# A change to a kernel

A Trainium2 kernel in raw Bass. Each change is traced through the code before it is run; then its result is given, and at the end why.

## The inputs

From the reference program:

~~~python
D_MODEL = 1024
BATCH = 1
SEQ = 256
DEPTH = 2
D_FF = 2816
GDN_HEADS = 4
GDN_HEAD_DIM = 128
GDN_CONV = 4
GDN_CHUNK = 64
GDN_KEY = GDN_HEADS * GDN_HEAD_DIM
GDN_VAL = GDN_HEADS * GDN_HEAD_DIM
SC_GROUPS = 4
SC_CHANNELS = 512
SC_CONV = 3
HYB_IN = 2 * GDN_KEY + 2 * GDN_VAL + 2 * GDN_HEADS + 3 * SC_CHANNELS
HYB_MIX = GDN_VAL + SC_CHANNELS
SWA_HEADS = 16
SWA_KV_HEADS = 4
SWA_HEAD_DIM = 64
SWA_WINDOW = 128
SWA_QKV = (SWA_HEADS + 2 * SWA_KV_HEADS) * SWA_HEAD_DIM
SWA_OUT = SWA_HEADS * SWA_HEAD_DIM
ROPE_THETA = 10000.0
RMS_EPS = 1e-6
L2_EPS = 1e-6
kernel_name = "hybrid_gdn_shortconv_swa_macaron"
_drawn_inputs = setup_inputs
def setup_inputs(seed: int = 0) -> dict:
    key = jax.random.key(seed)
    ks = iter(jax.random.split(key, 40))
    f32 = jnp.float32
    def nrm(shape, scale):
        return scale * jax.random.normal(next(ks), shape, f32)
    ne, no = (DEPTH + 1) // 2, DEPTH // 2
    D, F = D_MODEL, D_FF
    x = nrm((BATCH, SEQ, D), 1.0)
    ffn1_norm = 1.0 + nrm((DEPTH, D), 0.02)
    ffn1_w_gate = nrm((DEPTH, D, F), D ** -0.5)
    ffn1_w_up = nrm((DEPTH, D, F), D ** -0.5)
    ffn1_w_down = nrm((DEPTH, F, D), F ** -0.5)
    mix_norm = 1.0 + nrm((DEPTH, D), 0.02)
    ffn2_norm = 1.0 + nrm((DEPTH, D), 0.02)
    ffn2_w_gate = nrm((DEPTH, D, F), D ** -0.5)
    ffn2_w_up = nrm((DEPTH, D, F), D ** -0.5)
    ffn2_w_down = nrm((DEPTH, F, D), F ** -0.5)
    hyb_w_in = nrm((ne, D, HYB_IN), D ** -0.5)
    gdn_conv_w = nrm((ne, GDN_CONV, 2 * GDN_KEY + GDN_VAL), GDN_CONV ** -0.5)
    gdn_a_log = jnp.log(jax.random.uniform(next(ks), (ne, GDN_HEADS), f32, 1.0, 16.0))
    dt = jnp.exp(jax.random.uniform(next(ks), (ne, GDN_HEADS), f32, math.log(1e-3), math.log(1e-1)))
    gdn_dt_bias = dt + jnp.log(-jnp.expm1(-dt))
    gdn_out_norm = 1.0 + nrm((ne, GDN_HEAD_DIM), 0.02)
    sc_conv_w = nrm((ne, SC_CONV, SC_CHANNELS), SC_CONV ** -0.5)
    hyb_w_out = nrm((ne, HYB_MIX, D), HYB_MIX ** -0.5)
    swa_w_qkv = nrm((no, D, SWA_QKV), D ** -0.5)
    swa_b_qkv = nrm((no, SWA_QKV), 0.02)
    swa_sinks = nrm((no, SWA_HEADS), 0.5)
    swa_w_o = nrm((no, SWA_OUT, D), SWA_OUT ** -0.5)
    swa_b_o = nrm((no, D), 0.02)
    final_norm = 1.0 + nrm((D,), 0.02)
    return {"x": x,
            "ffn1_norm": ffn1_norm, "ffn1_w_gate": ffn1_w_gate, "ffn1_w_up": ffn1_w_up, "ffn1_w_down": ffn1_w_down,
            "mix_norm": mix_norm,
            "ffn2_norm": ffn2_norm, "ffn2_w_gate": ffn2_w_gate, "ffn2_w_up": ffn2_w_up, "ffn2_w_down": ffn2_w_down,
            "hyb_w_in": hyb_w_in, "gdn_conv_w": gdn_conv_w, "gdn_a_log": gdn_a_log, "gdn_dt_bias": gdn_dt_bias,
            "gdn_out_norm": gdn_out_norm, "sc_conv_w": sc_conv_w, "hyb_w_out": hyb_w_out,
            "swa_w_qkv": swa_w_qkv, "swa_b_qkv": swa_b_qkv, "swa_sinks": swa_sinks, "swa_w_o": swa_w_o,
            "swa_b_o": swa_b_o, "final_norm": final_norm}
def setup_inputs(seed=0):
    import zlib
    import numpy as np
    out = dict(_drawn_inputs(seed))
    spreads = {}
    factors = {'ffn1_norm': 4.058,
     'ffn2_norm': 6.202,
     'gdn_out_norm': 28.078,
     'swa_b_qkv': 28.816,
     'swa_sinks': 64.0,
     'swa_b_o': 30.112,
     'final_norm': 7.978,
     'swa_w_qkv': 4.078,
     'swa_w_o': 3.971}
    for name, (base, spread) in spreads.items():
        noise = np.random.default_rng([zlib.crc32(name.encode()), seed]).standard_normal(out[name].shape)
        drawn = base * np.exp(spread * noise) if base else spread * noise
        out[name] = __import__('jax').numpy.asarray(drawn.astype(out[name].dtype))
    for name, factor in factors.items():
        out[name] = (out[name] * factor).astype(out[name].dtype)
    return out
~~~

## The kernel

This version passes the check below. Parts that the changes do not touch are left out, as marked.

~~~python
from contextlib import ExitStack
from itertools import count
import concourse.bass as bass
from concourse import mybir
ALU = mybir.AluOpType
ACT = mybir.ActivationFunctionType
F32 = mybir.dt.float32
F32R = mybir.dt.float32r
AX = mybir.AxisListType
P = 128
RING = 3
CW = 256
# ... lines 13 to 47 left out
def trunk(nc, t, out):
    SEQ, D = t["x"].shape[1:]
# ... lines 50 to 52 left out
    TB = SEQ // P
# ... lines 54 to 68 left out
    with ExitStack() as ctx:
        def sb(name, shape, dt=F32):
            return ctx.enter_context(nc.sbuf_tensor(name, shape, dt))
        def sem(name):
            return ctx.enter_context(nc.semaphore(name))
# ... lines 74 to 78 left out
        ones = sb("ones", [P, P])
# ... lines 80 to 84 left out
        sinks = sb("swa_sink_cols", [P, 16])
# ... lines 86 to 104 left out
        silu = sb("silu", [P, 2 * SEQ])
# ... lines 106 to 115 left out
        work = sb("work", [P, 16 * 1024])
        rstd_half = work[:, 15 * 1024:15 * 1024 + SEQ]
        vec_rows = work[0:NVEC, 14 * 1024:14 * 1024 + P]
        bank = [ctx.enter_context(nc.psum_tensor(f"bank{n}", [P, 512], F32)) for n in range(8)]
        GATE, UP, ACC, AUX, AUX2 = bank[0], bank[1], bank[2:6], bank[6], bank[7]
# ... lines 121 to 167 left out
        vector_step = sem("vector_step")
        steps = count(1)
# ... lines 170 to 209 left out
        state_added = sem("state_added")
        state_ready = sem("state_ready")
        state_read = sem("state_read")
        rhs_ready = sem("rhs_ready")
        o_ready = sem("o_ready")
        o_squared = sem("o_squared")
        o_summed = sem("o_summed")
        o_scaled = sem("o_scaled")
        o_rooted = sem("o_rooted")
        o_diagonal = sem("o_diagonal")
        o_rows_ready = sem("o_rows_ready")
        z_silu = sem("z_silu")
        o_gate_done = sem("o_gate_done")
        o_final = sem("o_final")
        o_hi_ready = sem("o_hi_ready")
        o_split = sem("o_split")
        sc_conv_done = sem("sc_conv_done")
        conv_gated = sem("conv_gated")
        conv_hi_ready = sem("conv_hi_ready")
        conv_split = sem("conv_split")
        conv_done = {x: sem(f"conv_{x}_done") for x in "kqv"}
        swa_evacuated = sem("swa_evacuated")
        k_padded = sem("k_padded")
        k_rotated = sem("k_rotated")
        q_rotated = sem("q_rotated")
        k_transposed = sem("k_transposed")
        k_copied = sem("k_copied")
        q_transposed = sem("q_transposed")
        q_copied = sem("q_copied")
        scores_ready = sem("scores_ready")
        scores_read = sem("scores_read")
        max_ready = sem("max_ready")
# ... lines 242 to 247 stand in the diff
        o_transposed = sem("o_transposed")
        o_hi_done = sem("o_hi_done")
        o_lo_done = sem("o_lo_done")
        def load_table(func):
            k = next(spares)
            nc.scalar.activation(spare[:, k:k + 1], ones[:, 0:1], func)
        def number(ch):
            return ch[0] + RING * ch[1]
        def slot(ch):
            return ch[0] % RING
        def load(sp, ch, src, check=True):
            if check:
                sp.wait_ge(lo_split, number(ch) - RING + 1)
            n = src.shape[1]
            sp.dma_start(raw[:, slot(ch), :].rearrange("p (a b) -> p a b", a=n), src) \
              .then_inc(w_loaded[slot(ch)], 16)
        def split_hi(act_e, ch, check=True):
            act_e.wait_ge(w_loaded[slot(ch)], 16 * (ch[0] // RING + 1 + ch[1]))
            if check:
                act_e.wait_ge(w_used, number(ch) - RING + 1)
            nc.scalar.activation(w_hi[slot(ch)][:], raw[:, slot(ch), :], ACT.Copy).then_inc(hi_split, 1)
        def first_split(act_e, half):
            act_e.wait_ge((first_half_loaded, w_loaded[0])[half], 16)
            cols = slice(half * 1024, (half + 1) * 1024)
            nc.scalar.activation(w_hi[0][:, cols], raw[:, 0, cols], ACT.Copy) \
              .then_inc((first_half_split, hi_split)[half], 1)
        def split_lo(dve, ch):
            dve.wait_ge(hi_split, number(ch) + 1)
            nc.vector.tensor_tensor(w_lo[slot(ch)][:], raw[:, slot(ch), :], w_hi[slot(ch)][:].bitcast(F32),
                                    ALU.subtract).then_inc(lo_split, 1)
        def first_lo(dve, half):
            dve.wait_ge((first_half_split, hi_split)[half], 1)
            cols = slice(half * 1024, (half + 1) * 1024)
            nc.vector.tensor_tensor(w_lo[0][:, cols], raw[:, 0, cols], w_hi[0][:, cols].bitcast(F32),
                                    ALU.subtract).then_inc((first_lo_half, lo_split)[half], 1)
        def split_lo_half(dve, ch, part, by_rows=False, half_done=None):
# ... lines 284 to 289 left out
            nc.vector.tensor_tensor(half(w_lo[slot(ch)][:]), half(raw[:, slot(ch), :]),
                                    half(w_hi[slot(ch)][:].bitcast(F32)), ALU.subtract) \
# ... lines 292 to 301 left out
        def column_chunk(pe, ch, dst, m_hi, m_lo, pairs_ready=None, between=None, early=None):
            def step(kt, ft, start, stop, part=None):
                return product(dst[:, ft * SEQ:(ft + 1) * SEQ], slot(ch),
# ... lines 305 to 366 left out
        def first_norm_vector(dve):
            for j in range(PAIRS):
                dve.wait_ge(h_hi_ready, j + 1)
                for kt in (2 * j, 2 * j + 1):
                    g = norm_column(0) + kt
                    i = nc.vector.scalar_tensor_tensor(out=h_lo[kt],
                                                       in0=ACC[j][:, (kt % 2) * SEQ:(kt % 2 + 1) * SEQ],
                                                       scalar=vecT[:, g:g + 1], in1=h_hi[kt].bitcast(F32),
                                                       op0=ALU.mult, op1=ALU.subtract)
# ... lines 376 to 378 left out
        def norm_scalar(act_e, n, before_pair=None, before_last_square=None):
# ... lines 380 to 396 left out
        def norm_lo(dve, n, j):
            dve.wait_ge(h_hi_ready, PAIRS * n + j + 1)
            for kt in (2 * j, 2 * j + 1):
                g = norm_column(n) + kt
                i = nc.vector.scalar_tensor_tensor(out=h_lo[kt], in0=xT[:, kt, :], scalar=vecT[:, g:g + 1],
                                                   in1=h_hi[kt].bitcast(F32), op0=ALU.mult,
                                                   op1=ALU.subtract)
            i.then_inc(h_ready, 1)
        def norm_vector(dve, n, banks, ready, bias=None, early_split=None):
            for j in range(PAIRS):
# ... lines 407 to 410 left out
                if bias is None:
                    nc.vector.tensor_tensor(pair, banks[j][:], pair, ALU.add).then_inc(x_updated, 1)
                else:
                    for kt in (2 * j, 2 * j + 1):
                        i = nc.vector.scalar_tensor_tensor(
                            out=xT[:, kt, :], in0=banks[j][:, (kt % 2) * SEQ:(kt % 2 + 1) * SEQ],
                            scalar=bias[:, kt:kt + 1], in1=xT[:, kt, :], op0=ALU.add, op1=ALU.add)
# ... lines 418 to 423 left out
        def norm_sum(dve, n):
            dve.wait_ge(sq_ready, PAIRS * (n + 1))
            nc.vector.tensor_tensor(sq[:, 0:2, :], sq[:, 0:2, :], sq[:, 2:4, :], ALU.add).then_inc(sq_step, 1)
            dve.wait_ge(sq_step, 2 * n + 1)
            nc.vector.tensor_tensor(sq[:, 0, :], sq[:, 0, :], sq[:, 1, :], ALU.add).then_inc(sq_step, 1)
            dve.wait_ge(sq_step, 2 * n + 2)
            nc.vector.tensor_tensor(sq[:, 0, 0:SEQ], sq[:, 0, 0:SEQ], sq[:, 0, SEQ:2 * SEQ], ALU.add) \
              .then_inc(sq_summed, 1)
        def norm_var(dve, n):
            dve.wait_ge(ss_ready, n + 1)
            part = var[:, 0:SEQ + (TB if stages[n][0] == "swa" else 0)]
            nc.vector.tensor_scalar(part, AUX[:, 0:part.shape[1]], EPS, None, ALU.add).then_inc(var_step, 1)
            dve.wait_ge(var_step, n + 1)
            nc.vector.reciprocal(part, part).then_inc(var_ready, 1)
        def norm_rstd(act_e, n):
            act_e.wait_ge(var_ready, n + 1)
            cols = slice(0, SEQ + (TB if stages[n][0] == "swa" else 0))
            nc.scalar.activation(rstd[:, cols], var[:, cols], ACT.Sqrt).then_inc(rstd_ready, 1)
        def over_rows(row, tiles):
            return row.rearrange("p (a s) -> p a s", a=1).to_broadcast([P, tiles, SEQ])
# ... lines 444 to 449 left out
        def load_rest(sp):
            sp.dma_start(kon[:, P:K_END], t["constants"][:, P:K_END]).then_inc(rest_loaded, 16)
            sp.dma_start(sinks[:], t["swa_sinks"][0].partition_broadcast(P)).then_inc(rest_loaded, 16)
# ... lines 453 to 460 left out
        def ffn_sync(sp, f):
            c0 = first[f"ffn{f}"]
            wg, wu, wd = ffn_sources(f)
            if f == 0:
                for half, done in enumerate((first_half_loaded, w_loaded[0])):
                    kts = slice(half * KT // 2, (half + 1) * KT // 2)
                    sp.dma_start(raw[:, 0, half * 1024:(half + 1) * 1024].rearrange("p (a b) -> p a b", b=CW),
                                 wg[:, kts, 0:CW]).then_inc(done, 16)
# ... lines 469 to 471 left out
            def group(i):
                cols = bass.ds((i + 1) * CW, CW)
                load(sp, (c0 + 2, i), wg[:, :, cols], check=not isinstance(i, int) or i > 0 or c0 >= RING)
                load(sp, (c0 + 3, i), wu[:, :, cols])
# ... lines 476 to 482 left out
        def ffn_scalar(act_e, f, n):
            c0 = first[f"ffn{f}"]
            def gate_step(g):
# ... lines 486 to 488 left out
                nc.scalar.activation(silu[:], gate[:], ACT.Silu).then_inc(silu_ready, 1)
# ... lines 490 to 515 left out
        def ffn_vector(dve, f, n):
# ... lines 517 to 528 left out
            def lo_step(g):
                dve.wait_ge(act_hi_ready, NG * f + g + 1)
                hi, lo = (last_hi, last_lo) if isinstance(g, int) and g == NG - 1 else (act_hi[:], act_lo[:])
                nc.vector.tensor_tensor(lo.rearrange("p a b -> p (a b)"), act[:],
                                        hi.rearrange("p a b -> p (a b)").bitcast(F32),
                                        ALU.subtract).then_inc(act_ready, 1)
# ... lines 535 to 554 left out
        def ffn_pool(pool, f):
            pool.wait_ge(half_ready, f + 1)
            with pool.Fori(0, NG) as g:
                pool.wait_ge(silu_ready, g + (NG * f + 1))
                nc.gpsimd.tensor_tensor(silu_r[:].rearrange("p (a s) -> p a s", a=2),
                                        silu[:].rearrange("p (a s) -> p a s", a=2),
                                        over_rows(rstd_half[:], 2), ALU.mult).then_inc(silu_r_ready, 1)
        def ffn_tensor(pe, f, n):
            c0 = first[f"ffn{f}"]
            final = f == 3
            def down_chunk(ch, g, done=None, opens=False):
# ... lines 566 to 569 left out
                if final:
                    for b in range(TB):
                        for half in range(2):
                            for k in range(HG):
                                tok = slice(b * P, (b + 1) * P)
                                cols = slice(k * D + half * 512, k * D + (half + 1) * 512)
                                o = ACC[2 * b + half][:]
                                for st, mv in ((a_hi, w_hi), (a_lo, w_hi), (a_hi, w_lo)):
                                    last = nc.tensor.matmul(o, st[:, k, tok], mv[s][:, cols], start=False,
                                                            stop=False, skip_group_check=True)
                            if done is not None and (b, half) != (TB - 1, 1):
                                last.then_inc(done, 1)
                else:
                    for dt in range(KT):
# ... lines 584 to 587 left out
                        if done is not None and dt % 2 and dt < KT - 1:
                            last.then_inc(done, 1)
# ... lines 590 to 616 left out
            down_chunk((c0 + FFN_CHUNKS - 1, 0), NG - 1, done=fin_acc if final else acc_done)
        fin_t = work[:, 2048:4096]
        final_g = work[:, 4096:4096 + D]
        x_in = work[:, 0:TB * D].rearrange("p (b d) -> p b d", b=TB)
        y_out = work[:, 0:TB * D].rearrange("p (b d) -> p b d", b=TB)
# ... lines 622 to 630 left out
        def room(k, n=1):
            return work[:, k * 1024:(k + n) * 1024]
# ... lines 633 to 645 left out
        def spread(cols, b):
            return cols[:, b * HEADS:(b + 1) * HEADS].rearrange("p (h s) -> p h s", s=1) \
                .to_broadcast([P, HEADS, P])
        def wide(cols):
            return cols.rearrange("p (n s) -> p n s", s=1).to_broadcast([P, NS, P])
        def table(col, n):
            return kon[:, col:col + P].rearrange("p (a s) -> p a s", a=1).to_broadcast([P, n, P])
# ... lines 653 to 660 left out
        sc_u, sc_tmp, y_sc = sc_c, (gate, silu), sc_conv
# ... lines 662 to 699 left out
        def hyb_tensor_phase(pe, name):
            mm = nc.tensor.matmul
            if name == "gates":
                pe.wait_ge(wba_split, 1)
                for kt in range(KT):
                    cols = slice(kt * P, (kt + 1) * P)
                    mm(AUX2[:, 0:SEQ], wba_hi[:, cols], h_hi[kt], start=(kt == 0), stop=False)
                    mm(AUX2[:, 0:SEQ], wba_hi[:, cols], h_lo[kt], start=False, stop=False)
                    i = mm(AUX2[:, 0:SEQ], wba_lo[:, cols], h_hi[kt], start=False, stop=(kt == KT - 1))
# ... lines 709 to 714 left out
            if name == "pairs":
# ... lines 716 to 722 left out
                for b in range(TB):
                    for h in range(HEADS):
                        n = 16 + b * HEADS + h
                        i = mm(ACC[2][:, n:n + 1], tokens(kq_sq, b, h), ones[:, 0:1], start=True, stop=True)
                i.then_inc(k_summed, 1)
            if name == "decay":
# ... lines 729 to 737 left out
                mm(ACC[3][:], ones[:], g_diag[:, 512:1024], start=True, stop=True).then_inc(rows_summed, 1)
# ... lines 739 to 861 left out
            if name[:5] == "o_row":
                b = int(name[5:])
                pe.wait_ge(o_diagonal, b + 1)
                mm(AUX[:], ones[:], o_diag[:, b * 512:(b + 1) * 512], start=True, stop=True) \
                  .then_inc(o_rows_ready, 1)
        def hyb_vector_phase(dve, name):
# ... lines 868 to 871 left out
            if name == "gates_turned":
# ... lines 873 to 877 left out
                dve.wait_ge(vector_step, next(steps))
                for b in range(TB):
                    o = b * HEADS
                    i = v.tensor_tensor(tiny[:, T_Y, o:o + HEADS], tiny[:, T_A, o:o + HEADS], gate_par[:, 1, :],
                                        ALU.add)
                i.then_inc(vector_step, 1)
                dve.wait_ge(vector_step, next(steps))
                v.scalar_tensor_tensor(out=ty(T_NEG), in0=ty(T_Y), scalar=-1.0, in1=ty(T_Y), op0=ALU.mult,
                                       op1=ALU.min).then_inc(minus_abs, 1)
            if name == "gates_logged":
                dve.wait_ge(log_ready, 1)
                v.tensor_scalar(ty(T_W), ty(T_U), 1.0, None, ALU.add).then_inc(vector_step, 1)
                dve.wait_ge(vector_step, next(steps))
                v.scalar_tensor_tensor(out=ty(T_D), in0=ty(T_W), scalar=-1.0, in1=ty(T_U), op0=ALU.add,
                                       op1=ALU.subtract).then_inc(vector_step, 1)
                dve.wait_ge(vector_step, next(steps))
                v.reciprocal(ty(T_R), ty(T_W)).then_inc(vector_step, 1)
                dve.wait_ge(vector_step, next(steps))
                v.tensor_tensor(ty(T_D), ty(T_D), ty(T_R), ALU.mult).then_inc(vector_step, 1)
                dve.wait_ge(vector_step, next(steps))
                v.tensor_tensor(ty(T_X), ty(T_LN), ty(T_D), ALU.subtract).then_inc(vector_step, 1)
                dve.wait_ge(vector_step, next(steps))
                v.scalar_tensor_tensor(out=ty(T_X), in0=ty(T_Y), scalar=0.0, in1=ty(T_X), op0=ALU.max,
                                       op1=ALU.add).then_inc(vector_step, 1)
                dve.wait_ge(vector_step, next(steps))
# ... lines 903 to 910 left out
                v.tensor_scalar(ty(T_EB), ty(T_EB), 1.0, None, ALU.add).then_inc(vector_step, 1)
                dve.wait_ge(vector_step, next(steps))
                v.reciprocal(ty(T_BETA), ty(T_EB)).then_inc(vector_step, 1)
                dve.wait_ge(vector_step, next(steps))
            if name == "pairs":
                dve.wait_ge(k_summed, 1)
                v.tensor_scalar(ty(T_S), ACC[2][:, 16:24], 1e-6, None, ALU.add).then_inc(sums_ready, 1)
                dve.wait_ge(sums_ready, 1)
                v.reciprocal(ty(T_BS), ty(T_S)).then_inc(vector_step, 1)
                dve.wait_ge(vector_step, next(steps))
                v.tensor_tensor(ty(T_BS), ty(T_BS), ty(T_BETA), ALU.mult).then_inc(vector_step, 1)
                dve.wait_ge(vector_step, next(steps))
            if name == "first_inverse":
                dve.wait_ge(decay_ready, 1)
                v.tensor_tensor(cube(decay), cube(decay), wide(ty(T_BS)), ALU.mult).then_inc(vector_step, 1)
                dve.wait_ge(vector_step, next(steps))
# ... lines 927 to 932 left out
                dve.wait_ge(vector_step, next(steps))
                v.tensor_tensor(cube(inv_t), table(K_IDENT, NS), cube(inv_t), ALU.add) \
# ... lines 935 to 940 left out
                dve.wait_ge(vector_step, next(steps))
# ... lines 942 to 947 left out
            if name == "left3":
                v.tensor_tensor(cube(decay), cube(decay), table(K_TRI, NS), ALU.mult).then_inc(vector_step, 1)
                dve.wait_ge(vector_step, next(steps))
# ... lines 951 to 971 left out
            if name == "correction":
                dve.wait_ge(state_read, 1)
                for h in range(HEADS):
                    n = HEADS + h
                    i = v.scalar_tensor_tensor(out=one(rhs, 1, h), in0=head(ACC[0], h),
                                               scalar=tiny[:, T_NEGC, n:n + 1], in1=one(rhs, 1, h),
                                               op0=ALU.mult, op1=ALU.add)
                i.then_inc(rhs_ready, 1)
        def hyb_scalar_phase(act_e, name):
            a = nc.scalar.activation
            if name == "gates_turned":
                a(gate_par[:, 2, :], gate_par[:, 0, :], ACT.Exp)
                act_e.wait_ge(minus_abs, 1)
                a(ty(T_EB), ty(T_B), ACT.Exp, scale=-1.0)
                a(ty(T_U), ty(T_NEG), ACT.Exp).then_inc(gates_exp, 1)
                act_e.wait_ge(gates_exp, 1)
                a(ty(T_LN), ty(T_U), ACT.Ln, bias=1.0).then_inc(log_ready, 1)
                load_table(ACT.Exp)
            if name == "decay":
                for b in range(TB):
                    act_e.wait_ge(decay_arg, b + 1)
                    i = a(by_pair(decay, b), bank_pair((AUX, AUX2)[b]), ACT.Exp)
                i.then_inc(decay_ready, 1)
                act_e.wait_ge(g_summed, 1)
                a(ty(T_EGC), ACC[2][:, 0:8], ACT.Exp)
                a(ty(T_EKG), ACC[2][:, 8:16], ACT.Exp).then_inc(gates_raised, 1)
                act_e.wait_ge(rows_summed, 1)
                a(g_exp, ACC[3][:], ACT.Exp).then_inc(rows_exp, 1)
# ... lines 1000 to 1037 left out
        def hyb_pool(pool):
            pool.wait_ge(sums_ready, 1)
            nc.gpsimd.tensor_tensor(ty(T_SK), ty(T_S), ty(T_HALF), ALU.pow).then_inc(root_ready, 1)
            for b in range(TB):
                o = b * HEADS
                pool.wait_ge(o_scaled, b + 1)
                nc.gpsimd.tensor_tensor(tiny[:, T_RO, o:o + HEADS], tiny[:, T_OS, o:o + HEADS],
                                        tiny[:, T_MHALF, o:o + HEADS], ALU.pow).then_inc(o_rooted, 1)
# ... lines 1046 to 1125 left out
        def hyb_vector(dve, n):
# ... lines 1127 to 1129 left out
            def evacuate(m, dst):
                dve.wait_ge(w_used, c + m + 1)
                i = v.tensor_tensor(dst.rearrange("p (a s) -> p a s", a=2),
# ... lines 1133 to 1135 left out
            def conv(src, dst, taps, weight, tiles, done):
                for s in range(taps):
                    for x in tiles:
                        a, d = src[:, x * SEQ:(x + 1) * SEQ], dst[:, x * SEQ:(x + 1) * SEQ]
                        if s == 0:
                            i = v.tensor_scalar(d, a, weight(s, x), None, ALU.mult)
                        else:
                            i = v.scalar_tensor_tensor(out=d[:, s:], in0=a[:, 0:SEQ - s], scalar=weight(s, x),
                                                       in1=d[:, s:], op0=ALU.mult, op1=ALU.add)
                    if s < taps - 1:
                        i.then_inc(vector_step, 1)
                        dve.wait_ge(vector_step, next(steps))
                    else:
                        i.then_inc(done, 1)
            for m in range(HYB_IN):
# ... lines 1151 to 1170 left out
                if kind == "h":
# ... lines 1172 to 1174 left out
                    dve.wait_ge(vector_step, next(steps))
# ... lines 1176 to 1182 left out
                if m == 12:
                    dve.wait_ge(conv_hi_ready, 1)
                    v.tensor_tensor(m_lo[:, 4:8, :].rearrange("p a b -> p (a b)"), y_sc,
                                    m_hi[:, 4:8, :].rearrange("p a b -> p (a b)").bitcast(F32),
                                    ALU.subtract).then_inc(conv_split, 1)
                if m not in (0, 2, 4):
                    split_lo(dve, (c + m + RING, 0))
            def o_scale(b):
                o = b * HEADS
                dve.wait_ge(o_summed, b + 1)
                v.tensor_scalar(tiny[:, T_OS, o:o + HEADS], AUX2[:, o:o + HEADS], EPS * DK * 1e-6, None, ALU.add) \
# ... lines 1194 to 1206 left out
                dve.wait_ge(o_gate_done, b + 1)
                part = by_tile(o_gated)[:, :, b * P:(b + 1) * P]
                v.tensor_tensor(part, part, bank_pair(AUX), ALU.mult).then_inc(o_final, 1)
            def o_rest(b):
                dve.wait_ge(o_final, b + 1)
                dve.wait_ge(o_hi_ready, b + 1)
                v.tensor_tensor(m_lo[:, 0:4, b * P:(b + 1) * P], by_tile(o_gated)[:, :, b * P:(b + 1) * P],
                                m_hi[:, 0:4, b * P:(b + 1) * P].bitcast(F32), ALU.subtract).then_inc(o_split, 1)
            o_scale(0)
            o_gate(0)
            o_spread(0)
            o_scale(1)
            o_gate(1)
            o_finish(0)
            o_spread(1)
            o_rest(0)
            o_finish(1)
            o_rest(1)
        HD = 64
        KV = t["swa_w_qkv"].shape[2] // HD // 6
        GRP = 4
        QW = KV * GRP * HD
        SWA_COLS = [QW, QW + CW] + [g * CW for g in range(KV)]
        SCALE = float(HD) ** -0.5
        b_qkv = work[:, 0:QW + 2 * CW]
        k_pad = work[:, 1536:3072].rearrange("p (b g d) -> p b g d", b=TB, g=KV)
        v_tok = work[:, 3072:3584].rearrange("p (b c) -> p b c", b=TB)
        q_tok = [work[:, 3584 + 512 * n:4096 + 512 * n] for n in range(2)]
        qT = [work[:, 4608 + 512 * n:5120 + 512 * n] for n in range(2)]
        kT = [work[:, 5632 + 1024 * n:6656 + 1024 * n] for n in range(2)]
        score = [work[:, 7680 + 1536 * n:9216 + 1536 * n] for n in range(2)]
        prob_t = [work[:, 10752:12288], work[:, 13504:15040]]
# ... lines 1239 to 1244 stand in the diff
            return att[:, k, 2 * g + b, :]
        def score_part(g, b):
            s = score[g % 2]
            return (s[:, 0:512] if b == 0 else s[:, 512:1536]).rearrange("p (h k) -> p h k", h=GRP)
        def head_tok(ap):
            return ap.rearrange("p (b h d) -> p b h d", b=TB, d=HD)
        def angles(col, lo, hi):
            a = kon[:, col:col + 128].rearrange("p (b h d) -> p b h d", b=TB, h=1)[:, :, :, lo:hi]
            return a.to_broadcast([P, TB, GRP, hi - lo])
        def swa_bank(m):
            return ACC[3] if m == 2 else (GATE, UP)[m % 2]
        def swa_sync(sp):
            w = t["swa_w_qkv"][0].rearrange("(k p) f -> p k f", p=P)
            for m in range(SWA_IN):
                if m == 1:
                    sp.wait_ge(w_used, first["ffn2"] + 1)
                    sp.dma_start(b_qkv, t["swa_b_qkv"][0].partition_broadcast(P)).then_inc(bias_loaded, 16)
                load(sp, (first["swa_in"] + m, 0), w[:, :, SWA_COLS[m]:SWA_COLS[m] + CW])
            w = t["swa_w_o"][0].rearrange("(k p) f -> p k f", p=P)
            for m in range(SWA_OUT):
                load(sp, (first["swa_out"] + m, 0), w[:, :, m * CW:(m + 1) * CW])
        def swa_tensor(pe, n):
            c = first["swa_in"]
            mm, turn = nc.tensor.matmul, nc.tensor.transpose
            def token_chunk(m, half=None):
                if m >= 3:
                    pe.wait_ge(swa_evacuated, {3: 2, 4: 1, 5: 4}[m])
                ch = (c + m, 0)
                bk, s = swa_bank(m), slot(ch)
                def step(kt, b, passes, start=False, stop=False):
                    for n_pass in passes:
                        st, mv = ((h_hi, w_hi), (h_lo, w_hi), (h_hi, w_lo))[n_pass]
# ... lines 1277 to 1297 left out
            def turn_k():
                pe.wait_ge(k_rotated, 1)
                pe.wait_ge(k_padded, 1)
                for par in range(2):
                    for b in range(TB):
                        if par:
                            pe.wait_ge(k_copied, b + 1)
                        for g in range(KV):
                            o = 64 * (1 - par)
                            i = turn((AUX, AUX2)[b][:, g * P:(g + 1) * P], k_pad[:, b, g, o:o + P], ident)
                        i.then_inc(k_transposed, 1)
            def turn_q(g):
                pe.wait_ge(q_rotated, g + 1)
# ... lines 1311 to 1314 left out
                for x in range(2):
                    for b in range(TB):
                        i = turn(AUX[:, x * SEQ + b * P:x * SEQ + (b + 1) * P],
                                 q_tok[g % 2][:, b * CW + x * P:b * CW + (x + 1) * P], ident)
                i.then_inc(q_transposed, 1)
            def scores(g):
# ... lines 1321 to 1327 left out
                for h in range(GRP):
# ... lines 1329 to 1331 left out
                for h in range(GRP):
# ... lines 1333 to 1336 left out
            def turn_probs(g):
                pe.wait_ge(probs_ready, g + 1)
                if g < KV - 1:
# ... lines 1340 to 1342 left out
                for kb in range(2):
                    for h in range(GRP):
                        i = turn(ACC[kb][:, h * P:(h + 1) * P], score_part(g, 1)[:, h, kb * P:(kb + 1) * P], ident)
                for h in range(GRP):
                    i = turn(ACC[2][:, h * P:(h + 1) * P], score_part(g, 0)[:, h, :], ident)
                i.then_inc(probs_transposed, 1)
            def values(g):
                pe.wait_ge(prob_copied, 2 * g + 2)
                if g:
                    pe.wait_ge(o_normed, g)
                for h in range(GRP):
                    def p_t(k):
                        return prob_t[g % 2][:, k * 512 + h * P:k * 512 + (h + 1) * P]
                    v = v_tok[:, :, g * HD:(g + 1) * HD]
                    mm(ACC[3][:, CW + h * HD:CW + (h + 1) * HD], p_t(0), v[:, 0, :], start=True, stop=False)
                    mm(ACC[3][:, CW + h * HD:CW + (h + 1) * HD], p_t(1), v[:, 1, :], start=False, stop=True)
                    i = mm(ACC[3][:, h * HD:(h + 1) * HD], p_t(2), v[:, 0, :], start=True, stop=True)
                i.then_inc(values_summed, 1)
            def turn_o(g):
                pe.wait_ge(o_normed, g + 1)
                if g:
                    pe.wait_ge(o_lo_done, g)
                for x in range(2):
                    for b in range(TB):
                        i = turn(AUX2[:, x * SEQ + b * P:x * SEQ + (b + 1) * P],
                                 o_tok[g % 2][:, b * CW + x * P:b * CW + (x + 1) * P], ident)
# ... lines 1369 to 1379 left out
            def out(g, j):
                if j == 2 and g == 0:
                    pe.wait_ge(q_copied, KV)
                i = out_part(j, g, [2 * g, 2 * g + 1])
                if g == KV - 1:
# ... lines 1385 to 1403 left out
            turn_probs(2)
            out(0, 2)
            turn_o(1)
            values(2)
            out(1, 0)
            turn_probs(3)
            out(1, 1)
            turn_o(2)
            out(1, 2)
            values(3)
            out(2, 0)
            turn_o(3)
            out(2, 1)
            out(2, 2)
            for j in range(RING):
                out(3, j)
            out_part(RING, KV - 1, range(KT), part=0)
            out_part(RING, KV - 1, range(KT), part=1).then_inc(w_used, 1)
        def swa_scalar(act_e, n):
            a = nc.scalar.activation
            c = first["swa_in"]
            def copy_k():
                for par in range(2):
                    for b in range(TB):
                        act_e.wait_ge(k_transposed, 2 * par + b + 1)
                        dst = kT[par].rearrange("p (g s) -> p g s", g=KV)[:, :, b * P:(b + 1) * P]
                        a(dst, (AUX, AUX2)[b][:].rearrange("p (g s) -> p g s", g=KV), ACT.Copy) \
                          .then_inc(k_copied, 1)
            def copy_q(g):
                act_e.wait_ge(q_transposed, g + 1)
                if g >= 2:
                    act_e.wait_ge(scores_ready, g - 1)
# ... lines 1436 to 1448 stand in the diff
                    act_e.wait_ge(values_summed, g - 1)
                for k in range(2):
                    i = a(prob_t[g % 2][:, k * 512:(k + 1) * 512], ACC[k][:], ACT.Copy)
                i.then_inc(prob_copied, 1)
            def hi_o(g):
                act_e.wait_ge(o_transposed, g + 1)
                a(m_hi[:, 2 * g:2 * g + 2, :].rearrange("p a b -> p (a b)"), AUX2[:], ACT.Copy) \
                  .then_inc(o_hi_done, 1)
            for m in range(SWA_IN):
                if m == 2:
                    copy_k()
                if m >= 3:
                    copy_q(m - 3)
                if m == 4:
                    exps(0)
                if m == 5:
                    copy_probs(0)
                    exps(1)
                if m >= 2:
                    split_hi(act_e, (c + m + RING, 0))
            copy_q(3)
            copy_probs(1)
            hi_o(0)
            exps(2)
            copy_probs(2)
            hi_o(1)
            exps(3)
# ... lines 1476 to 1481 stand in the diff
            def evacuate(m, dst):
                dve.wait_ge(w_used, c + m + 1)
                if m == 0:
                    dve.wait_ge(bias_loaded, 16)
                for b in range(TB):
                    i = v.scalar_tensor_tensor(out=dst[:, b * CW:(b + 1) * CW],
                                               in0=swa_bank(m)[:, b * CW:(b + 1) * CW],
                                               scalar=rstd[:, SEQ + b:SEQ + b + 1],
                                               in1=b_qkv[:, SWA_COLS[m]:SWA_COLS[m] + CW], op0=ALU.mult, op1=ALU.add)
                i.then_inc(swa_evacuated, 1)
            def rotate(m, dst, done):
                dve.wait_ge(swa_evacuated, m + 1)
                x, s = head_tok(gate[:]), head_tok(silu_r[:])
                v.tensor_tensor(head_tok(silu[:]), x, angles(K_COS, 0, HD), ALU.mult)
                h = HD // 2
                v.tensor_tensor(s[:, :, :, 0:h], x[:, :, :, h:HD], angles(K_SIN, 0, h), ALU.mult)
# ... lines 1498 to 1506 stand in the diff
                    dve.wait_ge(probs_transposed, g - 1)
                for k in range(2):
                    v.tensor_tensor(score_part(g, 1)[:, 2 * k:2 * k + 2, :],
                                    ACC[k][:].rearrange("p (h k) -> p h k", h=2),
                                    kon[:, K_ATT1:K_ATT1 + 256].rearrange("p (a k) -> p a k", a=1)
                                    .to_broadcast([P, 2, 256]), ALU.add)
                v.tensor_tensor(score_part(g, 0), ACC[2][:].rearrange("p (h k) -> p h k", h=GRP),
                                table(K_ATT0, GRP), ALU.add).then_inc(scores_read, 1)
                if divide is not None:
                    divide(g - 2)
                dve.wait_ge(scores_read, g + 1)
                for b in (1, 0):
                    i = v.tensor_reduce(stat(A_MAX, g, b), score_part(g, b), AX.X, ALU.max)
                    if copy is not None and b:
# ... lines 1521 to 1562 stand in the diff
                    evacuate(m, gate[:])
# ... lines 1564 to 1598 stand in the diff
        stages = [("ffn", 0), ("hyb", 0), ("ffn", 1), ("ffn", 2), ("swa", 0), ("ffn", 3)]
        def update(n):
            kind, f = stages[n - 1]
            if kind == "ffn":
                base = PAIRS + (PAIRS - 1) * f
                end = first[f"ffn{f}"] + FFN_CHUNKS
                return ACC, [(acc_done, base + j + 1) for j in range(PAIRS - 1)] + [(w_used, end)]
            c = first[kind + "_out"]
            return (HYB_BANKS if kind == "hyb" else OUT_BANKS), [(w_used, c + j + 1) for j in range(PAIRS)]
        block = ctx.enter_context(nc.Block())
        @block.sync
        def _(sp):
            xt = t["x"][0].rearrange("(b p) d -> p b d", p=P)
            sp.dma_start(kon[:, 0:P], t["constants"][:, 0:P]).then_inc(ident_loaded, 16)
            sp.dma_start(x_in[:, :, 0:D // 4], xt[:, :, 0:D // 4]).then_inc(x_loaded, 16)
            sp.dma_start(x_in[:, :, D // 4:D // 2], xt[:, :, D // 4:D // 2]).then_inc(x_loaded2, 16)
            for kind, f in stages:
                (hyb_sync if kind == "hyb" else swa_sync)(sp) if kind != "ffn" else ffn_sync(sp, f)
            sp.wait_ge(w_used, first["ffn3"] + 1)
            sp.dma_start(final_g, t["final_norm"].partition_broadcast(P)).then_inc(final_loaded, 16)
            for b in range(TB):
                for half in range(2):
                    cols = slice(half * 512, (half + 1) * 512)
                    sp.wait_ge(out_ready, 2 * b + half + 1)
                    sp.dma_start(out[b * P:(b + 1) * P, cols], y_out[:, b, cols]).then_inc(stored, 16)
            sp.wait_ge(stored, 16 * 2 * TB)
        @block.gpsimd
        def _(pool):
            nc.gpsimd.memset(ones[:], 1.0).then_inc(set_up, 1)
            nc.gpsimd.memset(neg_half[:], -0.5).then_inc(set_up, 1)
            nc.gpsimd.memset(mean_ones[:], 1.0 / D).then_inc(set_up, 1)
            nc.gpsimd.memset(o_par[:, 0:1], 1.0 / DK).then_inc(set_up, 1)
            nc.gpsimd.memset(o_par[:, 1:2], EPS * DK).then_inc(set_up, 1)
            nc.gpsimd.memset(ty(T_HALF), 0.5).then_inc(set_up, 1)
            nc.gpsimd.memset(ty(T_MHALF), -0.5).then_inc(set_up, 1)
            nc.gpsimd.memset(wba_pad, 0.0).then_inc(wba_cleared, 1)
            pool.wait_ge(set_up, 7)
            for n, (kind, f) in enumerate(stages):
                if kind == "hyb":
                    pool.wait_ge(rest_loaded, 16 * 5)
                    pool.wait_ge(wba_hi_ready, 1)
                    nc.gpsimd.tensor_tensor(wba_lo, wba_pad, wba_hi.bitcast(F32), ALU.subtract) \
                      .then_inc(wba_split, 1)
                    hyb_pool(pool)
# ... lines 1643 to 1648 stand in the diff
                pool.wait_ge(fin_var, b + 1)
                nc.gpsimd.tensor_tensor(fin_r[:, b:b + 1], fin_v[:, b:b + 1], neg_half[:], ALU.pow) \
                  .then_inc(fin_rstd, 1)
        @block.scalar
        def _(act_e):
            xt = t["x"][0].rearrange("(b p) d -> p b d", p=P)
            for k, name in enumerate(("ffn1_norm", "mix_norm", "ffn2_norm")):
                if k == 1:
                    act_e.dma_start(x_in[:, :, D // 2:D], xt[:, :, D // 2:D]).then_inc(x_loaded3, 16)
                rows = vec_rows[k * DEPTH * KT:(k + 1) * DEPTH * KT, :]
                act_e.dma_start(rows, t[name].rearrange("l (k p) -> (l k) p", p=P)) \
                     .then_inc(vec_loaded if k else first_vec_loaded, 16)
            act_e.wait_ge(set_up, 1)
            nc.scalar.activation(fin_ss[:, 0, 0:1], ones[:, 0:1], ACT.Copy)
            act_e.dma_start(vec_rows[V_BO:V_BO + KT, :], t["swa_b_o"][0].rearrange("(k p) -> k p", p=P)) \
                 .then_inc(vec_loaded, 16)
            act_e.dma_start(vec_rows[V_CONV:V_CONV + 48, :],
                            t["gdn_conv_w"][0].rearrange("w (k p) -> (w k) p", p=P)) \
                 .then_inc(vec_loaded, 16)
            act_e.dma_start(vec_rows[V_SC:V_SC + 12, :], t["sc_conv_w"][0].rearrange("w (k p) -> (w k) p", p=P)) \
                 .then_inc(vec_loaded, 16)
            act_e.dma_start(vec_rows[V_GN:V_GN + 1, :], t["gdn_out_norm"]).then_inc(vec_loaded, 16)
            act_e.wait_ge(vec_ready, 1)
            for n, (kind, f) in enumerate(stages):
                c = first[{"ffn": f"ffn{f}", "hyb": "hyb_in", "swa": "swa_in"}[kind]]
                mixed = n > 0 and stages[n - 1][0] != "ffn"
                if n == 1:
                    act_e.wait_ge(vec_ready, 2)
                if n == 0:
                    first_norm_scalar(act_e)
                    keep_x(act_e, 0)
                else:
                    norm_scalar(act_e, n, (lambda j: j < 2 and split_hi(act_e, (c - 1 + j, 0))) if mixed else None,
# ... lines 1682 to 1705 left out
        def _(dve):
# ... lines 1707 to 1748 left out
            for b in range(TB):
                dve.wait_ge(fin_sq, 2 * b + 1)
                nc.vector.tensor_scalar(fin_v[:, b:b + 1], fin_ss[:, b, 0:1], 1.0 / D, EPS, ALU.mult, ALU.add) \
# ... lines 1752 to 1754 left out
                nc.vector.scalar_tensor_tensor(out=fin_v[:, b:b + 1], in0=fin_ss[:, b, 1:2], scalar=1.0 / D,
                                               in1=fin_v[:, b:b + 1], op0=ALU.mult, op1=ALU.add).then_inc(fin_var, 1)
                dve.wait_ge(fin_rstd, b + 1)
                for half in range(2):
                    cols = slice(half * 512, (half + 1) * 512)
                    nc.vector.scalar_tensor_tensor(out=y_out[:, b, cols], in0=ACC[2 * b + half][:],
                                                   scalar=fin_r[:, b:b + 1], in1=final_g[:, cols],
                                                   op0=ALU.mult, op1=ALU.mult).then_inc(out_ready, 1)
        @block.tensor
        def _(pe):
            def warm(times):
                for k in range(times):
                    nc.tensor.matmul(AUX2[:, 0:P], ones[:], ones[:], start=True, stop=True)
# ... lines 1768 to 1811 left out
~~~

## The check

Each version is built for the chip and then run in the instruction-level simulator with its race detector on. The run must end, and the outputs must be finite and agree with the reference within bounds. A version can fail by a data race, a semaphore race, a deadlock, NaN or inf, wrong values, a read of memory that it has not written, or a refusal by the build. The simulator fills memory that was never written with NaN and refuses most reads of bytes that still belong to an earlier tile. The race detector takes semaphore waits and drains, with what follows from them, as order. Queue order serves between TensorE's matmuls and transposes, except in the row-tile case below; on another engine it does not order a compute instruction's write after an earlier compute instruction's read, whatever the distance. It also counts as data races, when nothing orders them, two engines on one PSUM bank and 32-partition quadrant, reads included; two matmuls from different row tiles of one tiling mode into one bank and quadrant; and two Pool instructions in which different Q7 cores both read or both write the same 16 partitions, the cores being counted from each operand's start partition. A wait on an engine's compute instruction covers its earlier compute instructions. Most reads of SBUF or PSUM bytes last written under another tensor's name are refused, padding included.

## Change 1, to the kernel above

~~~diff
--- before.py
+++ after.py
@@ -242,6 +242,9 @@
         probs_ready = sem("probs_ready")
         probs_transposed = sem("probs_transposed")
         prob_copied = sem("prob_copied")
+        sinks_ready = sem("sinks_ready")
+        sinks_raised = sem("sinks_raised")
+        den_added = sem("den_added")
         den_ready = sem("den_ready")
         values_summed = sem("values_summed")
         o_normed = sem("o_normed")
@@ -1239,6 +1242,9 @@
         o_tok = [work[:, 12288 + 512 * n:12800 + 512 * n] for n in range(2)]
         att = work[:, 13312:13312 + 48 * KV].rearrange("p (k n h) -> p k n h", k=6, h=GRP)
         A_MAX, A_NEG, A_SUM, A_SINK, A_DEN, A_INV = range(6)
+        neg_sinks = work[:, 15040:15056]
+        def by_block(cols, g):
+            return cols[:, g * GRP:(g + 1) * GRP].rearrange("p (b h) -> p b h", b=1).to_broadcast([P, TB, GRP])
         def stat(k, g, b=None):
             if b is None:
                 return att[:, k, 2 * g:2 * g + 2, :]
@@ -1436,13 +1442,14 @@
                 a(qT[g % 2], AUX[:], ACT.Copy).then_inc(q_copied, 1)
             def exps(g):
                 act_e.wait_ge(max_ready, g + 1)
-                a(stat(A_DEN, g), stat(A_SINK, g), ACT.Exp)
                 for b in range(TB):
                     for h in range(GRP):
                         s = score_part(g, b)[:, h, :]
                         i = a(s, s, ACT.Exp, bias=stat(A_NEG, g, b)[:, h:h + 1], scale=SCALE,
                               accum_out=stat(A_SUM, g, b)[:, h:h + 1])
                 i.then_inc(probs_ready, 1)
+                act_e.wait_ge(sinks_ready, g + 1)
+                a(stat(A_DEN, g), stat(A_SINK, g), ACT.Exp).then_inc(sinks_raised, 1)
             def copy_probs(g):
                 act_e.wait_ge(probs_transposed, g + 1)
                 if g >= 2:
@@ -1476,6 +1483,17 @@
             copy_probs(3)
             hi_o(2)
             hi_o(3)
+        def swa_pool(pool):
+            for g in range(KV):
+                pool.wait_ge(max_ready, g + 1)
+                nc.gpsimd.tensor_tensor(stat(A_SINK, g), stat(A_NEG, g), by_block(sinks, g), ALU.add) \
+                  .then_inc(sinks_ready, 1)
+                pool.wait_ge(sinks_raised, g + 1)
+                nc.gpsimd.tensor_tensor(stat(A_DEN, g), stat(A_DEN, g), stat(A_SUM, g), ALU.add) \
+                  .then_inc(den_added, 1)
+                pool.wait_ge(den_added, g + 1)
+                nc.gpsimd.tensor_tensor(stat(A_INV, g), by_block(ones, 0), stat(A_DEN, g), ALU.divide) \
+                  .then_inc(den_ready, 1)
         def swa_vector(dve, n):
             v = nc.vector
             c = first["swa_in"]
@@ -1498,9 +1516,7 @@
                 v.tensor_tensor(s[:, :, :, h:HD], x[:, :, :, 0:h], angles(K_SIN, h, HD), ALU.mult) \
                   .then_inc(vector_step, 1)
                 dve.wait_ge(vector_step, next(steps))
-                for b in range(TB):
-                    i = v.tensor_tensor(dst(b), head_tok(silu[:])[:, b], s[:, b], ALU.add)
-                i.then_inc(done, 1)
+                v.tensor_tensor(dst, head_tok(silu[:]), s, ALU.add).then_inc(done, 1)
             def soft(g, divide=None, copy=None):
                 dve.wait_ge(scores_ready, g + 1)
                 if g >= 2:
@@ -1521,42 +1537,29 @@
                         copy(g - 1)
                 i.then_inc(vector_step, 1)
                 dve.wait_ge(vector_step, next(steps))
-                for b in range(TB):
-                    i = v.scalar_tensor_tensor(out=stat(A_MAX, g, b), in0=stat(A_MAX, g, b), scalar=SCALE,
-                                               in1=sinks[:, g * GRP:(g + 1) * GRP], op0=ALU.mult, op1=ALU.max)
-                i.then_inc(vector_step, 1)
-                dve.wait_ge(vector_step, next(steps))
-                for b in range(TB):
-                    v.tensor_tensor(stat(A_SINK, g, b), sinks[:, g * GRP:(g + 1) * GRP], stat(A_MAX, g, b),
-                                    ALU.subtract)
-                v.tensor_scalar(stat(A_NEG, g), stat(A_MAX, g), -1.0, None, ALU.mult).then_inc(max_ready, 1)
+                v.scalar_tensor_tensor(out=stat(A_NEG, g), in0=stat(A_MAX, g), scalar=-SCALE,
+                                       in1=by_block(neg_sinks, g), op0=ALU.mult, op1=ALU.min) \
+                 .then_inc(max_ready, 1)
             def copy_probs(g):
                 dve.wait_ge(probs_transposed, g + 1)
                 if g >= 2:
                     dve.wait_ge(values_summed, g - 1)
                 v.tensor_copy(prob_t[g % 2][:, 1024:1536], ACC[2][:]).then_inc(prob_copied, 1)
-            def divisors(g):
-                dve.wait_ge(probs_ready, g + 1)
-                v.tensor_tensor(stat(A_DEN, g), stat(A_DEN, g), stat(A_SUM, g), ALU.add) \
-                  .then_inc(vector_step, 1)
-                dve.wait_ge(vector_step, next(steps))
-                v.reciprocal(stat(A_INV, g), stat(A_DEN, g)).then_inc(den_ready, 1)
             def norm_o(g):
                 dve.wait_ge(values_summed, g + 1)
                 dve.wait_ge(den_ready, g + 1)
                 if g >= 2:
                     dve.wait_ge(o_transposed, g - 1)
-                for b in range(TB):
-                    inv_b = stat(A_INV, g, b).rearrange("p (h d) -> p h d", d=1).to_broadcast([P, GRP, HD])
-                    i = v.tensor_tensor(head_tok(o_tok[g % 2])[:, b],
-                                        ACC[3][:].rearrange("p (b h d) -> p b h d", b=TB, h=GRP)[:, b], inv_b,
-                                        ALU.mult)
-                i.then_inc(o_normed, 1)
+                inv_b = stat(A_INV, g).rearrange("p b (h d) -> p b h d", d=1).to_broadcast([P, TB, GRP, HD])
+                v.tensor_tensor(head_tok(o_tok[g % 2]), ACC[3][:].rearrange("p (b h d) -> p b h d", b=TB, h=GRP),
+                                inv_b, ALU.mult).then_inc(o_normed, 1)
             def lo_o(g):
                 dve.wait_ge(o_hi_done, g + 1)
                 v.tensor_tensor(m_lo[:, 2 * g:2 * g + 2, :].rearrange("p a b -> p (a b)"), AUX2[:],
                                 m_hi[:, 2 * g:2 * g + 2, :].rearrange("p a b -> p (a b)").bitcast(F32),
                                 ALU.subtract).then_inc(o_lo_done, 1)
+            v.tensor_scalar(neg_sinks, sinks[:], -1.0, None, ALU.mult).then_inc(vector_step, 1)
+            dve.wait_ge(vector_step, next(steps))
             dve.wait_ge(k_padded, 1)
             for m in range(SWA_IN):
                 if m != 1:
@@ -1564,35 +1567,31 @@
                 if m == 0:
                     evacuate(1, work[:, 3072:3584])
                     split_lo(dve, (c + RING, 0))
-                    rotate(m, lambda b: k_pad[:, b, :, HD:2 * HD], k_rotated)
+                    rotate(m, k_pad[:, :, :, HD:2 * HD], k_rotated)
                 if m >= 2:
                     g = m - 2
                     if g >= 2:
                         dve.wait_ge(q_transposed, g - 1)
-                    rotate(m, lambda b: head_tok(q_tok[g % 2])[:, b], q_rotated)
+                    rotate(m, head_tok(q_tok[g % 2]), q_rotated)
                 if m == 3:
                     soft(0)
                 if m == 4:
                     soft(1)
                     copy_probs(0)
-                    divisors(0)
                     split_lo(dve, (c + 3 + RING, 0))
                 if m == 5:
                     soft(2, norm_o, copy_probs)
                 if m in (1, 2):
                     split_lo(dve, (c + m + RING, 0))
-            divisors(1)
             lo_o(0)
             split_lo(dve, (c + 4 + RING, 0))
             soft(3)
             split_lo(dve, (c + 5 + RING, 0))
             norm_o(1)
             copy_probs(2)
-            divisors(2)
             lo_o(1)
             norm_o(2)
             copy_probs(3)
-            divisors(3)
             lo_o(2)
             norm_o(3)
             lo_o(3)
@@ -1643,6 +1642,7 @@
                 if kind == "swa":
                     pool.wait_ge(w_used, first["ffn2"] + 1)
                     nc.gpsimd.memset(work[:, 1536:3072], 0.0).then_inc(k_padded, 1)
+                    swa_pool(pool)
                 if kind == "ffn":
                     ffn_pool(pool, f)
             for b in range(TB):
~~~

### Trace

1. The hunks in order.
   - Semaphores `sinks_ready`, `sinks_raised` and `den_added` are added.
   - `neg_sinks = work[:, 15040:15056]` and the broadcasting helper `by_block` are added.
   - ScalarE `exps`: the sink exponential into `A_DEN` moves behind the score exponentials and now waits on `sinks_ready`.
   - `swa_pool` is new on Pool: `A_SINK`, `A_DEN` and `A_INV` for four groups.
   - `rotate`: the per-`b` final add becomes one instruction, with `dst` now an access pattern.
   - `soft`: the tail shrinks to one instruction writing `A_NEG`. `divisors` is deleted and `norm_o` is merged over `b`. A negation of `sinks` opens `swa_vector`.
   - Call sites: `rotate` arguments change and four `divisors` calls go.
   - The Pool block calls `swa_pool(pool)` after the `k_pad` memset.

2. Space of `neg_sinks`. With TB=2 and KV=4, `att` is 13312 to 13312+192=13504, `prob_t[1]` is 13504 to 15040, and `rstd_half` starts at 15360. So 15040:15056 lies in a gap of the attention layout. The bytes are columns of `work`, read under the same name. The DVE writes all 16 columns before its own reads.

3. Do earlier users of columns 15040:15056 race with that write, which sits before `dve.wait_ge(k_padded, 1)`? Earlier stages may use that area; the room assignments are left out. By the stage list, `("ffn", 1)` and `("ffn", 2)` lie between the hybrid stage and this one. In each, the DVE consumes ScalarE results (`act_hi_ready`), and the stage update waits on `(w_used, end)`, the last TensorE chunk. Hybrid reads on those engines are thus ordered by chains of waits. Pool's hybrid work precedes its `silu_r` products, which feed the same chain. The last visible FFN use of `work` in this range is `rstd_half` at 15360, which is disjoint. Any placement of `last_hi` there is in a left-out line.

4. Is `sinks` loaded when read? It is one of the `rest_loaded` transfers. Pool itself executes `pool.wait_ge(rest_loaded, 16 * 5)` in the hybrid stage, then computes `wba_lo` and signals `wba_split`, on which TensorE waits. The DVE consumes what follows from that matmul. So both readers are behind the load, and the DVE's new read at the start of this stage is still behind the hybrid stage. `ones` is written by Pool's first memset, covered by `pool.wait_ge(set_up, 7)`.

5. Arithmetic. Before, M = max(SCALE·m, sink), `A_NEG` = −M and `A_SINK` = sink − M. Now `scalar=-SCALE` with `ALU.mult` then `ALU.min` against −sink gives min(−SCALE·m, −sink) = −M. Pool adds `sinks` to `A_NEG`, giving sink − M again. Denominator exp(sink − M) + sum is unchanged. It is about 1 or more, since M is the larger of the two arguments, so the 64-times sinks cannot make it zero or overflow. `ones / A_DEN` replaces a reciprocal.

6. Shapes of the small operands. `att` is "p (k n h)" with k=6, h=4, hence n=8. `stat(k, g)` is [128, 2, 4] over rows 2g and 2g+1. For g=0, `by_block` takes columns 0:4 as [128,1,4], broadcast to [128,2,4]; for g=3, columns 12:16, the last of 16. The outer step is zero, as in the existing `table` and `over_rows`. The head order within a group agrees with the removed `sinks[:, g * GRP:(g + 1) * GRP]`. `by_block(ones, 0)` is ones columns 0:4.

7. Merged four-dimensional operands. `k_pad` is 1536 = 2·4·192 columns, so `k_pad[:, :, :, 64:128]` has free steps 768, 192, 1 with counts 2, 4, 64. `head_tok(silu[:])` is [128,2,4,64]. Are three free dimensions legal for the instruction? The same `rotate` already issues `s[:, :, :, 0:h]` with `angles(...)`, the latter with three unmergeable free dimensions, and the Trainium skill's DVE page gives this instruction's layout as three 3-D patterns. In `norm_o`, `inv_b` has steps 4, 1, 0 and counts 2, 4, 64; output and `ACC[3]` have steps 256, 64, 1. It equals the two per-`b` instructions. One input is PSUM and one SBUF, which the PSUM rule allows.

8. Pool operands are all SBUF, fp32, on 128 partitions from 0, so the ban on GpSimd in PSUM does not apply. Every core works on its own 16 partitions, so no two cores cross between neighbours. `ALU.pow` is already issued through the same call; the Trainium skill does not say anything on `divide` for Pool, so its acceptance is a small residual risk.

9. Counter of `vector_step`. One increment and one `next(steps)` are added for `neg_sinks`. `soft` loses one pair and keeps the pair after the reductions. Each removed `divisors` held one pair. Increments and waits stay matched in DVE order.

10. Handshake for g=0: the DVE raises `max_ready` to 1. Pool adds into `A_SINK` and raises `sinks_ready` to 1. ScalarE finishes the eight score exponentials, passes `wait_ge(sinks_ready, 1)`, writes `A_DEN` and raises `sinks_raised` to 1. Pool then reads `A_DEN` and `A_SUM`; the latter was written by earlier ScalarE instructions, which the wait covers. `den_added` reaches 1 and Pool waits on it before the division reads `A_DEN`. `den_ready` is 1 and `norm_o(0)` proceeds. For g=3 all values are 4. Each new semaphore has one incrementing engine and is never cleared. `A_NEG` is read by ScalarE and Pool at once, two reads of SBUF.

11. Can the new wait in `exps` close a cycle? Pool at group g needs `max_ready` g+1, which `exps(g)` has already needed, and completion of group g−1, which needs only the earlier `exps(g-1)`. No Pool step waits on TensorE or on the DVE beyond `max_ready`. The DVE needs `den_ready` 1 inside `soft(2)` at m=5, before `max_ready` 3. ScalarE runs `exps(0)` at m=4, fed by `soft(0)` at m=3. `norm_o(1)` follows `soft(3)`; `exps(1)` needs only `max_ready` 2. `norm_o(2)` follows `soft(3)` too, and `exps(2)` needs `max_ready` 3. `norm_o(3)` needs `exps(3)`, whose `max_ready` 4 came from `soft(3)`. ScalarE's `hi_o(1)` before `exps(3)` needs `turn_o(1)`, hence `norm_o(1)`, hence `exps(1)`, already issued. No cycle.

12. Did the deleted `dve.wait_ge(probs_ready, g + 1)` protect anything else? Rewriting of `score[g % 2]` in `soft(2)` is guarded by `probs_transposed`, and TensorE raises that only after `wait_ge(probs_ready, g + 1)`. ScalarE's score reads are therefore still covered. `prob_t` writes keep their `values_summed` wait. `norm_o` keeps `values_summed`, and `o_transposed` for g≥2. `k_padded` is raised by the memset before `swa_pool` is reached, so the DVE's start is not held back; `ffn_pool` for ffn3 follows after `den_ready` 4.

13. Weighing. The riskiest new access is Pool's read of `A_DEN` and `A_SUM`, closed by `pool.wait_ge(sinks_raised, g + 1)`. Second is the early `neg_sinks` write, ordered by the two FFN stages before it. Remaining doubt lies in left-out placements in `work` and in the divide on Pool. The forecast is a pass.

Verdict before the run: it passes the check (chance of passing: 89 in 100).

### Result

The version was refused by the build.

~~~text
AssertionError: tensor_tensor on nc.gpsimd: divide with in0 dt.float32, in1 dt.float32 and out dt.float32 has no Pool-engine datapath: with a floating-point out the Pool engine runs only pow, or add, subtract and mult on floating-point inputs (neuron-cc: NCC_IBIR766 "the Pool engine only supports pow/add/subtract/mult for float TensorTensor", or NCC_IXCG966 / NCC_IXCG083 when in0 is a 32- or 64-bit integer); use nc.vector.tensor_tensor
  line 1801, in build: trunk(nc, t, out)
  line 1624, in trunk: @block.gpsimd
  line 1645, in _: swa_pool(pool)
  line 1495, in swa_pool: nc.gpsimd.tensor_tensor(stat(A_INV, g), by_block(ones, 0), stat(A_DEN, g), ALU.divide) \
~~~

## Trying a fix

The message refuses `divide` on nc.gpsimd: with a floating-point output the Pool engine runs only pow, add, subtract and mult. Line 1495 is the change's own `nc.gpsimd.tensor_tensor(stat(A_INV, g), by_block(ones, 0), stat(A_DEN, g), ALU.divide)`, reached from `swa_pool(pool)` at 1645; all three operands are fp32. Step 8 left this acceptance open as a small risk. The deleted `divisors` used `v.reciprocal` instead. A repair needs the reciprocal by an accepted operation. A DVE reciprocal would also do, but would hand back work that the change moved to Pool. Raising `A_DEN` to -1 with pow keeps it there and needs a constant of -1. The other printed Pool operations are add, subtract, mult and pow, so none needs mending.

~~~diff
--- before.py
+++ after.py
@@ -1244,4 +1244,5 @@
         A_MAX, A_NEG, A_SUM, A_SINK, A_DEN, A_INV = range(6)
         neg_sinks = work[:, 15040:15056]
+        neg_one = work[:, 15056:15060]
         def by_block(cols, g):
             return cols[:, g * GRP:(g + 1) * GRP].rearrange("p (b h) -> p b h", b=1).to_broadcast([P, TB, GRP])
@@ -1485,4 +1486,6 @@
             hi_o(3)
         def swa_pool(pool):
+            pool.wait_ge(max_ready, 1)
+            nc.gpsimd.memset(neg_one, -1.0).then_inc(den_added, 1)
             for g in range(KV):
                 pool.wait_ge(max_ready, g + 1)
@@ -1492,6 +1495,6 @@
                 nc.gpsimd.tensor_tensor(stat(A_DEN, g), stat(A_DEN, g), stat(A_SUM, g), ALU.add) \
                   .then_inc(den_added, 1)
-                pool.wait_ge(den_added, g + 1)
-                nc.gpsimd.tensor_tensor(stat(A_INV, g), by_block(ones, 0), stat(A_DEN, g), ALU.divide) \
+                pool.wait_ge(den_added, g + 2)
+                nc.gpsimd.tensor_tensor(stat(A_INV, g), stat(A_DEN, g), by_block(neg_one, 0), ALU.pow) \
                   .then_inc(den_ready, 1)
         def swa_vector(dve, n):
~~~

Pow is on the message's accepted list and already issued on fp32 by Pool. `neg_one` takes columns 15056:15060, between `neg_sinks` and `rstd_half` at 15360, and is written only after `max_ready` reaches 1, behind the earlier stages. Its memset adds one to `den_added`, so the wait becomes g + 2 and covers both memset and sum. The base is positive. Remaining risks are pow's rounding, left-out uses of `work` and faults of the change that the build refusal hid. Chance of passing: 84 in 100.

The patched version passed the check.

The run confirms that the build takes the power of -1 and that outputs agree within bounds; the patched version was not run on a chip. The patch cures the fault for the check and keeps the division's work on Pool. It takes four columns of `work` that the printed attention layout leaves free; that no left-out line uses them is not shown. The memset's wait on `max_ready` is for the same count as the first wait of Pool's loop. No run tested the placement of `neg_one` alone.

## Why change 1 failed

With a floating-point output, Pool's `tensor_tensor` has no divide; the rule comes from the build's message. Before the change, `divisors` took the reciprocal on the DVE, so Pool never met a division. The assertion fires while the program is being built, before any semaphore or value could matter.

On a chip. The build refuses this version, so no program exists and nothing reaches a chip.

The trace in hindsight. Step 8 went wrong. It let `ALU.pow` stand for `ALU.divide`: "`ALU.pow` is already issued through the same call", and it left divide as "a small residual risk". A shared call says nothing of which operations Pool has. The rule itself is printed in the message, but the code gave signs: every Pool `tensor_tensor` printed in the kernel before the change uses mult, subtract or pow, and the three pow calls, with exponents 0.5 in `T_HALF` and −0.5 in `T_MHALF` and `neg_half`, compute roots on Pool. Reciprocals in the printed parts go to `v.reciprocal` or `nc.vector.reciprocal`.

Step 7 cites a layout of three 3-D patterns as support; the build stopped in the Pool block, and the patched version keeps those merged operands and passes. Steps 10 and 11 traced the semaphores and found no cycle; the patched version keeps that chain, with one more count on `den_added`. Step 5's arithmetic is not contradicted.

To carry over. When arithmetic moves from the DVE to Pool, check each ALU operation with its dtypes against what Pool runs: by the message here, a floating-point `tensor_tensor` there has pow, add, subtract and mult, and no divide.
